# A change to a kernel

A Trainium2 kernel in Tile for eight cores. Each change is traced through the code before it is run; then its result is given, and at the end why.

## The inputs

From the reference program:

~~~python
D_MODEL = 1024
BATCH = 1
SEQ = 1024
DEPTH = 1
N_SB_HEADS = 8
SB_HEAD_DIM = 64
SB_WIDTH = N_SB_HEADS * SB_HEAD_DIM
POOL_WINDOWS = (2, 4, 8, 16)
N_POOL_GROUPS = len(POOL_WINDOWS)
POOL_GROUP_DIM = 128
POOL_WIDTH = N_POOL_GROUPS * POOL_GROUP_DIM
MIX_WIDTH = SB_WIDTH + POOL_WIDTH
IN_PROJ_WIDTH = 3 * SB_WIDTH + POOL_WIDTH
Q_BLOCK = 128
N_EXPERT_GROUPS = 4
EXPERTS_PER_GROUP = 4
N_EXPERTS = N_EXPERT_GROUPS * EXPERTS_PER_GROUP
TOP_K_IN_GROUP = 2
EXPERT_HIDDEN = 512
DEEPNORM_ALPHA = (2.0 * DEPTH) ** 0.25
DEEPNORM_BETA = (8.0 * DEPTH) ** -0.25
LN_EPS = 1e-5
N_MOD = 6
kernel_name = "hybrid_stickbreak_pool_hmoe_deepnorm_adaln"
_drawn_inputs = setup_float32
def setup_float32(seed: int = 0) -> dict:
    key = jax.random.key(0)
    ks = jax.random.split(key, 20)
    f32 = jnp.float32
    n = lambda k, shape, s: jax.random.normal(k, shape, f32) * s
    d = D_MODEL
    w_in = n(ks[4], (DEPTH, d, IN_PROJ_WIDTH), d ** -0.5)
    v_cols = jnp.zeros((IN_PROJ_WIDTH,), f32).at[2 * SB_WIDTH:3 * SB_WIDTH].set(1.0)
    w_in = w_in * (1.0 + (DEEPNORM_BETA - 1.0) * v_cols)
    return {
        "x": n(ks[0], (BATCH, SEQ, d), 1.0),
        "c": n(ks[1], (BATCH, d), 1.0),
        "w_ada": n(ks[2], (DEPTH, d, N_MOD * d), 0.1 * d ** -0.5),
        "b_ada": n(ks[3], (DEPTH, N_MOD * d), 0.01),
        "w_in": w_in,
        "w_pool": n(ks[5], (DEPTH, N_POOL_GROUPS, POOL_GROUP_DIM, POOL_GROUP_DIM), POOL_GROUP_DIM ** -0.5),
        "pool_scale": 1.0 + n(ks[6], (DEPTH, POOL_WIDTH), 0.05),
        "w_out": n(ks[7], (DEPTH, MIX_WIDTH, d), DEEPNORM_BETA * MIX_WIDTH ** -0.5),
        "ln1_g": 1.0 + n(ks[8], (DEPTH, d), 0.02),
        "ln1_b": n(ks[9], (DEPTH, d), 0.02),
        "w_router_group": n(ks[10], (DEPTH, d, N_EXPERT_GROUPS), d ** -0.5),
        "b_router_group": n(ks[11], (DEPTH, N_EXPERT_GROUPS), 0.01),
        "w_router_expert": n(ks[12], (DEPTH, d, N_EXPERTS), d ** -0.5),
        "b_router_expert": n(ks[13], (DEPTH, N_EXPERTS), 0.01),
        "w_gate": n(ks[14], (DEPTH, N_EXPERTS, d, EXPERT_HIDDEN), d ** -0.5),
        "w_up": n(ks[15], (DEPTH, N_EXPERTS, d, EXPERT_HIDDEN), DEEPNORM_BETA * d ** -0.5),
        "w_down": n(ks[16], (DEPTH, N_EXPERTS, EXPERT_HIDDEN, d), DEEPNORM_BETA * EXPERT_HIDDEN ** -0.5),
        "ln2_g": 1.0 + n(ks[17], (DEPTH, d), 0.02),
        "ln2_b": n(ks[18], (DEPTH, d), 0.02),
    }
def setup_float32(seed=0):
    import zlib
    import numpy as np
    out = dict(_drawn_inputs(seed))
    spreads = {}
    factors = {'b_ada': 6.167,
     'pool_scale': 3.402,
     'ln1_g': 24.574,
     'ln1_b': 23.372,
     'b_router_group': 200.0,
     'b_router_expert': 200.0,
     'ln2_g': 23.757,
     'ln2_b': 23.998,
     'w_router_expert': 19.226,
     'w_router_group': 6.523,
     'w_gate': 5.814,
     'w_up': 5.431,
     'w_down': 5.434}
    for name, (base, spread) in spreads.items():
        noise = np.random.default_rng([zlib.crc32(name.encode()), seed]).standard_normal(out[name].shape)
        drawn = base * np.exp(spread * noise) if base else spread * noise
        out[name] = __import__('jax').numpy.asarray(drawn.astype(out[name].dtype))
    for name, factor in factors.items():
        out[name] = (out[name] * factor).astype(out[name].dtype)
    return out
def setup_inputs():
    return {k: jnp.asarray(v).astype(jnp.bfloat16) for k, v in setup_float32(0).items()}
~~~

## The kernel

This version passes the check below.

~~~python
import numpy as np
import concourse.bass as bass
from concourse import mybir
F32 = mybir.dt.float32
F16 = mybir.dt.float16
BF = mybir.dt.bfloat16
U32 = mybir.dt.uint32
ACT = mybir.ActivationFunctionType
OP = mybir.AluOpType
AX = mybir.AxisListType
ALPHA = 2.0 ** 0.25
EPS = 1e-5
GROUPS = [list(range(8))]
CAP = 40
def input_shard_spec():
    ax = ("core_a", "core_b", "hbm")
    return {
        "x": (None, ax, None),
        "c": (None, ax),
        "w_ada": (None, ax, None),
    }
def _pool_consts():
    b = np.zeros((4, 128, 3, 128), np.float32)
    for g, w in enumerate((2, 4, 8, 16)):
        for t in range(128):
            for s in range(128):
                if 0 <= t - s < w:
                    b[g, s, 0, t] = 1.0 / w
                    b[g, s, 2, t] = 1.0 / min(t + 1, w)
                if 0 <= t + 128 - s < w:
                    b[g, s, 1, t] = 1.0 / w
            b[g, t, 0, t] -= 1.0
            b[g, t, 2, t] -= 1.0
    return b.astype(np.float16)
def kernel(tc, ins, outs):
    from contextlib import ExitStack
    nc = tc.nc
    V, S, T, G, SY = nc.vector, nc.scalar, nc.tensor, nc.gpsimd, nc.sync
    pid = nc.partition_id()
    idx = np.arange(128)
    poolc = nc.inline_tensor(_pool_consts(), name="poolc")
    tri_np = np.zeros((128, 5, 128), np.float16)
    tri_np[:, 0, :] = -1.0 * (idx[:, None] >= idx[None, :])
    tri_np[:, 1, :] = -1.0
    tri_np[:, 2, :] = np.eye(128)
    tri_np[:, 3, :] = (idx[:, None] <= idx[None, :])
    tri_np[:, 4, :] = -30000.0 * (idx[:, None] >= idx[None, :])
    tric = nc.inline_tensor(tri_np, name="tric")
    eyec = nc.inline_tensor(np.eye(128, dtype=np.float32), name="eyec")
    iotac = nc.inline_tensor(np.tile(np.arange(1, CAP + 1, dtype=np.float16)[None, :], (128, 16)), name="iotac")
    misc_np = np.zeros((128, 16), np.float32)
    misc_np[:, 0:16] = np.arange(16)[None, :]
    miscc = nc.inline_tensor(misc_np, name="miscc")
    with ExitStack() as ctx:
        ep = ctx.enter_context
        cst = ep(tc.tile_pool(name="cst", bufs=1))
        wk = ep(tc.tile_pool(name="wk", bufs=2))
        wka = ep(tc.tile_pool(name="wka", bufs=4))
        big = ep(tc.tile_pool(name="big", bufs=1))
        psA = ep(tc.tile_pool(name="psA", bufs=6, space=bass.MemoryType.PSUM))
        psO = ep(tc.tile_pool(name="psO", bufs=2, space=bass.MemoryType.PSUM))
        def pst(name, shape=(128, 512), dt=F32):
            return psA.tile(list(shape), dt, name=name, tag="a")
        xo = big.tile([128, 1024], BF, name="xo")
        SY.dma_start(out=xo[:], in_=ins["x"][0])
        tri = cst.tile([128, 5, 128], F16, name="tri")
        S.dma_start(out=tri[:], in_=tric[:, :, :])
        cT = cst.tile([128, 1], BF, name="cT")
        S.dma_start(out=cT[:], in_=ins["c"].rearrange("a p -> p a"))
        wada = big.tile([128, 6144], BF, name="wada", tag="sp")
        SY.dma_start(out=wada[:, 0:2048], in_=ins["w_ada"][0, :, 0:2048])
        bad = cst.tile([48, 128], BF, name="bad")
        S.dma_start(out=bad[:], in_=ins["b_ada"].rearrange("a (t p) -> (a t) p", p=128))
        win = big.tile([128, 8, 4, 64], BF, name="win", tag="win")
        wsrc = ins["w_in"][0].rearrange("(k p) (s c) -> p k s c", p=128, c=512)
        for s in range(4):
            SY.dma_start(out=win[:, :, s, :], in_=wsrc[:, :, s, bass.ds(pid * 64, 64)])
        ident16 = tri[:, 2, :]
        idb = cst.tile([128, 128], BF, name="idb")
        G.tensor_copy(idb[:], ident16)
        half = cst.tile([128, 8], F32, name="half")
        G.memset(half[:], -0.5)
        warm = cst.tile([128, 8], F32, name="warm")
        G.memset(warm[:], 1.0)
        G.tensor_tensor(warm[:, 0:1], warm[:, 0:1], half[:, 0:1], OP.pow)
        def stats(srcs, nm, eps):
            s6 = cst.tile([128, len(srcs), 6], F32, name=nm + "s")
            mvx = cst.tile([128, 2], F32, name=nm + "m")
            rr = cst.tile([128, 1], F32, name=nm + "r")
            for h, a in enumerate(srcs):
                V.bn_stats(s6[:, h, :], a)
            V.bn_aggr(mvx[:], s6[:])
            V.tensor_scalar(rr[:], mvx[:, 1:2], eps, None, OP.add)
            G.tensor_tensor(rr[:], rr[:], half[:, 0:1], OP.pow)
            return mvx[:, 0:1], rr[:, 0:1]
        mu0, rr0 = stats([xo[:, 0:512], xo[:, 512:1024]], "l0", EPS)
        xn = big.tile([128, 1024], F16, name="xn", tag="xn")
        xT = big.tile([128, 8, 128], F16, name="xT", tag="xT")
        xg = [big.tile([128, 8, 4, 128], F16, name="xg%d" % h, tag="xg%d" % h) for h in range(2)]
        for h in range(2):
            V.tensor_scalar(xn[:, h * 512:(h + 1) * 512], xo[:, h * 512:(h + 1) * 512], mu0, rr0, OP.subtract, OP.mult)
            pt = pst("pt", (128, 4, 128), F16)
            for i in range(4):
                k = h * 4 + i
                T.transpose(pt[:, i, :], xn[:, k * 128:(k + 1) * 128], ident16)
            (S.copy if h else V.tensor_copy)(xT[:, h * 4:(h + 1) * 4], pt[:])
        cs = cst.tile([128, 1], F16, name="cs")
        S.activation(cs[:], cT[:], ACT.Silu)
        pbd = pst("pbd", (128, 48), BF)
        T.transpose(pbd[:], bad[:], idb[0:48, 0:48])
        bsc = cst.tile([128, 48], F32, name="bsc")
        V.tensor_scalar(bsc[:], pbd[:], 0.125, None, OP.mult)
        mym = cst.tile([128, 48], F32, name="mym")
        modA = cst.tile([128, 8, 16], F32, name="modA")
        modB = cst.tile([128, 8, 32], F32, name="modB")
        mp = cst.tile([128, 48], F32, name="mp")
        def matvec(t0, t1):
            pm = pst("pm")
            for t in range(t0, t1):
                T.matmul(pm[:, t:t + 1], wada[:, t * 128:(t + 1) * 128], cs[:, 0:1], start=True, stop=True)
            V.tensor_tensor(mym[:, t0:t1], pm[:, t0:t1], bsc[:, t0:t1], OP.add)
        wbot = big.tile([128, 4, 1024], BF, name="wbot")
        wtop = big.tile([128, 4, 1024], BF, name="wtop", tag="wt")
        wpl = cst.tile([64, 8, 128], BF, name="wpl")
        psc = cst.tile([128, 4], BF, name="psc")
        psc32 = cst.tile([128, 4], F32, name="psc32")
        lnr = big.tile([128, 4, 1024], BF, name="lnr")
        bm = cst.tile([128, 3, 128], F16, name="bm")
        with tc.collective(replica_groups=GROUPS, shared_outs=[xg[0][:], xg[1][:], modA[:]], sems=3) as cc:
            rA, r0, r1 = cc.sems
            matvec(0, 16)
            iA = cc.remote_dma_broadcast_einops(modA[:], mym[:, 0:16], remote_sem=rA, repeat="R p f -> S p R f")
            i0 = cc.remote_dma_broadcast_einops(xg[0][:].rearrange("p r k t -> p r (k t)"), xT[:, 0:4].rearrange("p k t -> p (k t)"), remote_sem=r0, repeat="R p f -> S p R f")
            i1 = cc.remote_dma_broadcast_einops(xg[1][:].rearrange("p r k t -> p r (k t)"), xT[:, 4:8].rearrange("p k t -> p (k t)"), remote_sem=r1, repeat="R p f -> S p R f")
            cc.wait_inc(rA, iA, acquire=[modA[:]])
            for t in (wada[0:1, 2048:2049], wbot[0:1, 0, 0:1], wtop[:, 0, 0:1], lnr[:, 0, 0:1], wpl[0:1, 0, 0:1], bm[0:1, 0, 0:1]):
                G.tensor_copy(t, modA[0:t.shape[0], 0, 0:1])
            SY.dma_start(out=wada[:, 2048:], in_=ins["w_ada"][0, :, 2048:])
            SY.dma_start(out=bm[:], in_=poolc[bass.ds(pid // 2, 1), :, :, :].rearrange("o p a b -> p (o a) b"))
            SY.dma_start(out=wpl[:], in_=ins["w_pool"][0].rearrange("g (h c) e -> c (g h) e", c=64))
            SY.dma_start(out=psc[:], in_=ins["pool_scale"].rearrange("a (g e) -> e (a g)", e=128))
            SY.dma_start(out=wbot[:], in_=ins["w_out"][0, 512:1024, :].rearrange("(g p) n -> p g n", p=128))
            for r in range(8):
                SY.dma_start(out=wtop[16 * r:16 * r + 16], in_=ins["w_out"][0, 64 * r:64 * r + 64, :].rearrange("(h q) n -> q h n", q=16))
            V.tensor_reduce(mp[:, 0:16], modA[:].rearrange("p r t -> p t r"), AX.X, OP.add)
            cc.wait_inc(r0, i0, acquire=[xg[0][:]])
            cc.wait_inc(r1, i1, acquire=[xg[1][:]])
        V.tensor_scalar(mp[:, 8:16], mp[:, 8:16], 1.0, None, OP.add)
        sh16 = cst.tile([128, 8], F16, name="sh16")
        V.tensor_copy(sh16[:], mp[:, 0:8])
        sc1 = mp[:, 8:16]
        ws = big.tile([128, 8, 256], F16, name="ws", tag="ws")
        for k in range(8):
            if k % 3 < 2:
                V.tensor_scalar(ws[:, k], win[:, k].rearrange("p s c -> p (s c)"), sc1[:, k:k + 1], None, OP.mult)
            else:
                S.activation(ws[:, k], win[:, k].rearrange("p s c -> p (s c)"), ACT.Copy, scale=sc1[:, k:k + 1])
        pb = pst("pb")
        for j in range(2):
            for k in range(8):
                T.matmul(pb[:, j:j + 1], win[:, k, 2 * j:2 * j + 2, :].rearrange("p s c -> p (s c)"), sh16[:, k:k + 1], start=(k == 0), stop=(k == 7))
        bqk = cst.tile([128, 2], F32, name="bqk")
        V.tensor_copy(bqk[:], pb[:, 0:2])
        S.activation(warm[:, 1:2], warm[:, 0:1], ACT.Softplus)
        def keep_warm(n, lhsT, rhs):
            pwm = pst("pwm")
            for i in range(n):
                T.matmul(pwm[:], lhsT, rhs, start=True, stop=True)
        keep_warm(10, ws[:, 0, 0:128], xn[:, 0:512])
        qT = big.tile([128, 1024], F16, name="qT")
        G.memset(qT[64:128], 0.0)
        kT = big.tile([128, 1024], F16, name="kT")
        G.memset(kT[64:128], 0.0)
        pq = [pst("pq%d" % h) for h in range(2)]
        for kh in range(2):
            for h in range(2):
                for i in range(4):
                    k = kh * 4 + i
                    T.matmul(pq[h][:], ws[:, k, 0:128], xg[kh][:, 4 * h:4 * h + 4, i, :], start=(k == 0), stop=(k == 7))
        for h in range(2):
            V.tensor_scalar(qT[0:64, h * 512:(h + 1) * 512], pq[h][0:64], bqk[0:64, 0:1], 0.125, OP.add, OP.mult)
            S.activation(kT[0:64, h * 512:(h + 1) * 512], pq[h][64:128], ACT.Identity, bias=bqk[64:128, 0:1])
        vp = big.tile([128, 8, 128], F16, name="vp")
        vpT = big.tile([128, 1024], F16, name="vpT")
        def proj_vp(h):
            pv = pst("pv")
            for k in range(8):
                T.matmul(pv[:], ws[:, k, 128:256], xg[k // 4][:, 4 * h:4 * h + 4, k % 4, :], start=(k == 0), stop=(k == 7))
            V.tensor_scalar(vpT[:, h * 512:(h + 1) * 512], pv[:], bqk[:, 1:2], None, OP.add)
        def turn_vp(h):
            pt = pst("ptv", (128, 4, 128), F16)
            for i in range(4):
                T.transpose(pt[:, i, :], vpT[:, h * 512 + i * 128:h * 512 + (i + 1) * 128], ident16)
            V.tensor_copy(vp[:, h * 4:(h + 1) * 4, :], pt[:])
        spt = big.tile([128, 4608], F16, name="spt", tag="sp")
        sst = big.tile([128, 3584], F16, name="sst", tag="ss")
        offs, n0 = {}, 0
        for h in range(2):
            for kb in range(4 * h + 4):
                offs[kb, h] = n0 - max(kb * 128, h * 512)
                n0 += (h + 1) * 512 - max(kb * 128, h * 512)
        offs2, n0 = {}, 0
        for h in range(2):
            for kb in range(4 * h + 3):
                a = max((kb + 1) * 128, h * 512)
                offs2[kb, h] = n0 - a
                n0 += (h + 1) * 512 - a
        def sp(kb, h, a, e):
            o = offs[kb, h]
            return spt[:, o + a:o + e]
        def ss(kb, h, a, e):
            o = offs2[kb, h]
            return sst[:, o + a:o + e]
        def rng(kb, h):
            lo = kb * 128
            return lo, max(lo, h * 512), (h + 1) * 512
        def logits(pz, kb, h, last):
            lo, a, e = rng(kb, h)
            o = h * 512
            dg = lo >= h * 512
            T.matmul(pz[:, a - o:], kT[:, lo:lo + 128], qT[:, a:e], start=True, stop=(last and not dg))
            if dg:
                T.matmul(pz[:, a - o:a - o + 128], ident16, tri[:, 4, :], start=False, stop=last)
        def soft(h, kbs):
            for kb in kbs:
                lo, a, e = rng(kb, h)
                pz = pst("pz")
                logits(pz, kb, h, True)
                S.activation(sp(kb, h, a, e), pz[:, a - h * 512:], ACT.Softplus)
                if kb > 0:
                    if lo >= h * 512:
                        V.tensor_copy(ss(kb - 1, h, a, a + 128), sp(kb, h, a, a + 128))
                        if a + 128 < e:
                            V.tensor_tensor(ss(kb - 1, h, a + 128, e), ss(kb, h, a + 128, e), sp(kb, h, a + 128, e), OP.add)
                    else:
                        V.tensor_tensor(ss(kb - 1, h, a, e), ss(kb, h, a, e), sp(kb, h, a, e), OP.add)
        po = [psO.tile([128, 512], F32, name="po%d" % h, tag="o") for h in range(2)]
        def weights(h, kb):
            o = h * 512
            lo, a, e = rng(kb, h)
            pz = pst("pz2")
            logits(pz, kb, h, False)
            a2 = a + 128 if lo >= o else a
            T.matmul(pz[:, a - o:], tri[:, 0, :], sp(kb, h, a, e), start=False, stop=(a2 >= e))
            if a2 < e:
                T.matmul(pz[:, a2 - o:], tri[:, 1, :], ss(kb, h, a2, e), start=False, stop=True)
            at = wka.tile([128, 512], F16, name="at")
            S.activation(at[:, a - o:], pz[:, a - o:], ACT.Exp)
            return h, kb, at
        def values(h, kb, at):
            o = h * 512
            lo, a, e = rng(kb, h)
            T.matmul(po[h][:, a - o:], vp[:, kb, :], at[:, a - o:], start=(kb == 0), stop=(kb == 4 * h + 3))
        snd = big.tile([64, 8, 128], F16, name="snd", tag="xT")
        sndp = big.tile([64, 8, 128], F16, name="sndp")
        def pool(h):
            pp = pst("pp")
            for i in range(4):
                b = h * 4 + i
                o = pp[0:64, i * 128:(i + 1) * 128]
                if b == 0:
                    T.matmul(o, vp[:, 0, 64:128], bm[:, 2, :], start=True, stop=True)
                else:
                    T.matmul(o, vp[:, b, 64:128], bm[:, 0, :], start=True, stop=False)
                    T.matmul(o, vp[:, b - 1, 64:128], bm[:, 1, :], start=False, stop=True)
            V.tensor_copy(sndp[:, h * 4:(h + 1) * 4].rearrange("p s t -> p (s t)"), pp[0:64])
        wr = cst.tile([128, 8, 20], BF, name="wr")
        br = cst.tile([128, 20], BF, name="br")
        iot = cst.tile([128, 16, CAP], F16, name="iot")
        msc = cst.tile([128, 16], F32, name="msc")
        eye32 = cst.tile([128, 128], F32, name="eye32")
        wg = big.tile([128, 2, 8, 512], BF, name="wg", tag="wg")
        wu = big.tile([128, 2, 8, 512], BF, name="wu")
        wd = big.tile([128, 2, 4, 1024], BF, name="wd")
        SY.dma_start(out=wr[:, :, 0:4], in_=ins["w_router_group"][0].rearrange("(k p) n -> p k n", p=128))
        SY.dma_start(out=wr[:, :, 4:20], in_=ins["w_router_expert"][0].rearrange("(k p) n -> p k n", p=128))
        SY.dma_start(out=br[:, 0:4], in_=ins["b_router_group"][0:1, :].to_broadcast([128, 4]))
        SY.dma_start(out=br[:, 4:20], in_=ins["b_router_expert"][0:1, :].to_broadcast([128, 16]))
        SY.dma_start(out=iot[:].rearrange("p a b -> p (a b)"), in_=iotac[:, :])
        SY.dma_start(out=msc[:], in_=miscc[:, :])
        SY.dma_start(out=eye32[:], in_=eyec[:, :])
        for t in (wg[0:1, 0, 0, 0:1], wu[0:1, 0, 0, 0:1], wd[0:1, 0, 0, 0:1]):
            G.tensor_copy(t, modA[0:1, 0, 0:1])
        for j, n in enumerate(("ln1_g", "ln1_b", "ln2_g", "ln2_b")):
            SY.dma_start(out=lnr[:, j, :], in_=ins[n][0:1, :].to_broadcast([128, 1024]))
        def load_expert(x):
            SY.dma_start(out=wg[:, x], in_=ins["w_gate"][0, bass.ds(pid + 8 * x, 1)].rearrange("o (k p) n -> p (o k) n", p=128))
            SY.dma_start(out=wu[:, x], in_=ins["w_up"][0, bass.ds(pid + 8 * x, 1)].rearrange("o (k p) n -> p (o k) n", p=128))
            SY.dma_start(out=wd[:, x], in_=ins["w_down"][0, bass.ds(pid + 8 * x, 1)].rearrange("o (k p) n -> p (o k) n", p=128))
        load_expert(0)
        G.tensor_copy(psc32[:], psc[:])
        soft(0, (3, 2, 1, 0))
        with tc.collective(replica_groups=GROUPS, shared_outs=[modB[:]], sems=1) as cc:
            (rB,) = cc.sems
            matvec(16, 48)
            iB = cc.remote_dma_broadcast_einops(modB[:], mym[:, 16:48], remote_sem=rB, repeat="R p f -> S p R f")
            cc.wait_inc(rB, iB, acquire=[modB[:]])
        proj_vp(0)
        soft(1, (7, 6, 5, 4))
        turn_vp(0)
        proj_vp(1)
        soft(1, (3, 2))
        turn_vp(1)
        soft(1, (1, 0))
        V.tensor_reduce(mp[:, 16:48], modB[:].rearrange("p r t -> p t r"), AX.X, OP.add)
        V.tensor_scalar(mp[:, 16:24], mp[:, 16:24], 1.0, None, OP.add)
        V.tensor_scalar(mp[:, 32:48], mp[:, 32:48], 1.0, None, OP.add)
        gt1, sh2, sc2, gt2 = [mp[:, 8 * s:8 * s + 8] for s in (2, 3, 4, 5)]
        grow = big.tile([128, 2, 1024], F16, name="grow")
        g16 = cst.tile([128, 16], F16, name="g16")
        V.tensor_scalar(g16[:, 0:8], gt1, 1.0 / ALPHA, None, OP.mult)
        V.tensor_scalar(g16[:, 8:16], gt2, 1.0 / ALPHA, None, OP.mult)
        def build_grow(j):
            for h in range(2):
                pg = pst("pg")
                for i in range(4):
                    k = j * 8 + h * 4 + i
                    T.matmul(pg[:, i * 128:(i + 1) * 128], g16[:, k:k + 1].to_broadcast([128, 128]), ident16, start=True, stop=True)
                V.tensor_copy(grow[:, j, h * 512:(h + 1) * 512], pg[:])
        wbg = big.tile([128, 4, 1024], F16, name="wbg", tag="wbg")
        wtg = big.tile([128, 4, 1024], F16, name="wtg")
        wr32 = cst.tile([128, 8, 20], F32, name="wr32")
        wrm = cst.tile([128, 8, 24], F32, name="wrm")
        brr = cst.tile([128, 24], F32, name="brr")
        csum = cst.tile([128, 24], F32, name="csum")
        ones = cst.tile([128, 1], F32, name="ones")
        G.memset(wrm[:], 0.0)
        G.memset(brr[:], -3.0e38)
        G.memset(ones[:], 1.0)
        def build_router():
            V.tensor_copy(wr32[:], wr[:])
            V.tensor_tensor(wrm[:, :, 0:4], wr32[:, :, 0:4], sc2.unsqueeze(2).to_broadcast([128, 8, 4]), OP.mult)
            V.tensor_tensor(wrm[:, :, 8:24], wr32[:, :, 4:20], sc2.unsqueeze(2).to_broadcast([128, 8, 16]), OP.mult)
            pbr = pst("pbr", (128, 64))
            for k in range(8):
                T.matmul(pbr[:, 0:20], sh2[:, k:k + 1].to_broadcast([128, 128]), wr32[:, k, :], start=(k == 0), stop=(k == 7))
            for k in range(8):
                T.matmul(pbr[:, 32:56], ones[:].to_broadcast([128, 128]), wrm[:, k, :], start=(k == 0), stop=(k == 7))
            V.tensor_tensor(brr[:, 0:4], pbr[:, 0:4], br[:, 0:4], OP.add)
            V.tensor_tensor(brr[:, 8:24], pbr[:, 4:20], br[:, 4:20], OP.add)
            V.tensor_copy(csum[:], pbr[:, 32:56])
        todo = [(h, kb) for h in range(2) for kb in range(4 * h + 4)]
        queue = []
        for n, (h, kb) in enumerate(todo):
            queue.append(weights(h, kb))
            if n == 1:
                pool(0)
                pool(1)
            if n == 3:
                rcvp = big.tile([64, 8, 128], F16, name="rcvp")
                with tc.collective(replica_groups=GROUPS, shared_outs=[rcvp[:]], sems=1) as cc:
                    (recv,) = cc.sems
                    inc = cc.remote_dma_broadcast_einops(rcvp[:], sndp[:], remote_sem=recv, rearrange="R p S f -> S p R f")
                    cc.wait_inc(recv, inc, acquire=[rcvp[:]])
            if n == 4:
                build_grow(0)
                V.tensor_tensor(wbg[:], wbot[:], grow[:, 0:1, :].to_broadcast([128, 4, 1024]), OP.mult)
            if len(queue) > 2:
                values(*queue.pop(0))
                if n == 5:
                    V.tensor_copy(snd[:, 0:4].rearrange("p s t -> p (s t)"), po[0][0:64])
        while queue:
            values(*queue.pop(0))
        V.tensor_tensor(wtg[:], wtop[:], grow[:, 0:1, :].to_broadcast([128, 4, 1024]), OP.mult)
        V.tensor_copy(snd[:, 4:8].rearrange("p s t -> p (s t)"), po[1][0:64])
        rcv = big.tile([128, 4, 128], F16, name="rcv")
        with tc.collective(replica_groups=GROUPS, shared_outs=[rcv[:]], sems=1) as cc:
            (recv,) = cc.sems
            inc = cc.remote_dma_broadcast_einops(rcv[:], snd[:], remote_sem=recv, rearrange="R (h q) S f -> S (R q) h f", sizes={"q": 16})
            cc.wait_inc(recv, inc, acquire=[rcv[:]])
        build_router()
        build_grow(1)
        for t in (wg[0:1, 1, 0, 0:1], wu[0:1, 1, 0, 0:1], wd[0:1, 1, 0, 0:1]):
            G.tensor_copy(t, rcv[0:1, 0, 0:1])
        load_expert(1)
        pmt = pst("pmt", (128, 4, 128))
        mT = big.tile([128, 4, 128], F16, name="mT")
        for g in range(4):
            for u in range(2):
                T.matmul(pmt[:, g, :], wpl[:, 2 * g + u, :], rcvp[:, 2 * g + u, :], start=(u == 0), stop=(u == 1))
        for g in range(4):
            V.tensor_scalar(mT[:, g, :], pmt[:, g, :], psc32[:, g:g + 1], None, OP.mult)
        pmix = [pst("pmix") for h in range(2)]
        for h in range(2):
            sl = slice(h * 512, (h + 1) * 512)
            T.matmul(pmix[h][:], idb[:], xo[:, sl], start=True, stop=False)
            for g in range(4):
                T.matmul(pmix[h][:], mT[:, g, :], wbg[:, g, sl], start=False, stop=False)
        for h in range(2):
            sl = slice(h * 512, (h + 1) * 512)
            for r in range(4):
                T.matmul(pmix[h][:], rcv[:, r, :], wtg[:, r, sl], start=False, stop=(r == 3))
        mu, rr = stats([pmix[0][:], pmix[1][:]], "l1", EPS / ALPHA ** 2)
        x1 = big.tile([128, 1024], F32, name="x1", tag="win")
        for h in range(2):
            sl = slice(h * 512, (h + 1) * 512)
            V.scalar_tensor_tensor(x1[:, sl], pmix[h][:], mu, lnr[:, 0, sl], OP.subtract, OP.mult)
            V.scalar_tensor_tensor(x1[:, sl], x1[:, sl], rr, lnr[:, 1, sl], OP.mult, OP.add)
        xnT = big.tile([128, 8, 128], F32, name="xnT", tag="ws")
        pl = psO.tile([128, 512], F32, name="pl", tag="o")
        for h in range(2):
            sl = slice(h * 512, (h + 1) * 512)
            pt = pst("ptr", (128, 4, 128))
            for i in range(4):
                k = h * 4 + i
                T.transpose(pt[:, i, :], x1[:, k * 128:(k + 1) * 128], eye32[:])
            S.copy(xnT[:, h * 4:(h + 1) * 4], pt[:])
            for i in range(4):
                k = h * 4 + i
                T.matmul(pl[:, 0:24], xnT[:, k, :], wrm[:, k, :], start=(k == 0), stop=(k == 7))
        mu2, rr2 = stats([x1[:, 0:512], x1[:, 512:1024]], "l2", EPS)
        xn16 = big.tile([128, 1024], F16, name="xn16", tag="xn")
        nmr = cst.tile([128, 1], F32, name="nmr")
        V.scalar_tensor_tensor(nmr[:], mu2, -1.0, rr2, OP.mult, OP.mult)
        for h in range(2):
            sl = slice(h * 512, (h + 1) * 512)
            S.activation(xn16[:, sl], x1[:, sl], ACT.Identity, bias=nmr[:], scale=rr2)
        lgt = cst.tile([128, 24], F32, name="lgt")
        lg = cst.tile([128, 24], F32, name="lg")
        V.scalar_tensor_tensor(lgt[:], csum[:], nmr[:, 0:1], brr[:], OP.mult, OP.add)
        V.scalar_tensor_tensor(lg[:], pl[:, 0:24], rr2, lgt[:], OP.mult, OP.add)
        gm = cst.tile([128, 4], F32, name="gm")
        gs = cst.tile([128, 8], F32, name="gs")
        g8 = lg[:, 0:8]
        gv = cst.tile([128, 8], F32, name="gv")
        gi = cst.tile([128, 8], U32, name="gi")
        V.max(gv[:], g8)
        V.max_index(gi[:], gv[:], g8)
        V.tensor_scalar(gs[:, 1:2], gv[:, 0:1], -1.0, None, OP.mult)
        S.activation(gm[:], lg[:, 0:4], ACT.Exp, bias=gs[:, 1:2], accum_out=gs[:, 2:3])
        gif = cst.tile([128, 8], F32, name="gif")
        V.tensor_copy(gif[:], gi[:])
        pen = cst.tile([128, 4], F32, name="pen")
        V.tensor_scalar(pen[:], msc[:, 0:4], gif[:, 0:1], -3.0e38, OP.not_equal, OP.mult)
        em = cst.tile([128, 16], F32, name="em")
        V.tensor_tensor(em[:].rearrange("p (g j) -> p g j", g=4), lg[:, 8:24].rearrange("p (g j) -> p g j", g=4), pen[:].unsqueeze(2).to_broadcast([128, 4, 4]), OP.add)
        ev = cst.tile([128, 8], F32, name="ev")
        ei = cst.tile([128, 8], U32, name="ei")
        V.max(ev[:], em[:])
        V.max_index(ei[:], ev[:], em[:])
        eif = cst.tile([128, 8], F32, name="eif")
        V.tensor_copy(eif[:], ei[:])
        c1 = cst.tile([128, 16], F32, name="c1")
        c2 = cst.tile([128, 16], F32, name="c2")
        sel = cst.tile([128, 16], F16, name="sel")
        V.tensor_scalar(c1[:], msc[:, 0:16], eif[:, 0:1], None, OP.is_equal)
        V.tensor_scalar(c2[:], msc[:, 0:16], eif[:, 1:2], None, OP.is_equal)
        V.tensor_tensor(sel[:], c1[:], c2[:], OP.add)
        prk = pst("prk", (128, 16))
        T.matmul(prk[:], tri[:, 3, :], sel[:], start=True, stop=True)
        rk = cst.tile([128, 16], F16, name="rk")
        V.tensor_tensor(rk[:], prk[:], sel[:], OP.mult)
        oh = big.tile([128, 16, CAP], F16, name="oh")
        for x in range(2):
            V.tensor_tensor(oh[:, 8 * x:8 * x + 8], iot[:, 0:8], rk[:, 8 * x:8 * x + 8].unsqueeze(2).to_broadcast([128, 8, CAP]), OP.is_equal)
        eSt = big.tile([128, 2, 8, 8, CAP], F16, name="eS", tag="wt")
        eS = [eSt[:, x] for x in range(2)]
        eR = [big.tile([128, 8, 8, CAP], F16, name="eR%d" % x, tag="xg%d" % x) for x in range(2)]
        NS = 8 * CAP
        GR = ((0, 16), (16, 16), (32, 8))
        yr = big.tile([128, 2, 3, 1024], BF, name="yr", tag="sp")
        with tc.collective(replica_groups=GROUPS, shared_outs=[eR[0][:], eR[1][:]], sems=2) as cc:
            incs = []
            for x in range(2):
                for k in range(8):
                    pe = pst("pe", (128, 8, CAP))
                    T.matmul(pe[:], xn16[:, k * 128:(k + 1) * 128], oh[:, 8 * x:8 * x + 8, :], start=True, stop=True)
                    if k % 2:
                        V.tensor_scalar(eSt[:, x, :, k, :], pe[:], sc2[:, k:k + 1], sh2[:, k:k + 1], OP.mult, OP.add)
                    else:
                        S.activation(eSt[:, x, :, k, :], pe[:], ACT.Identity, bias=sh2[:, k:k + 1], scale=sc2[:, k:k + 1])
                incs.append(cc.remote_dma_broadcast_einops(eR[x][:].rearrange("p r k j -> p r (k j)"), eSt[:, x].rearrange("p r k j -> p r (k j)"), remote_sem=cc.sems[x], rearrange="R p S f -> S p R f"))
            for x in range(2):
                cc.wait_inc(cc.sems[x], incs[x], acquire=[eR[x][:]])
        d2 = cst.tile([128, 4], F32, name="d2")
        V.tensor_tensor(d2[:, 0:1], ev[:, 1:2], ev[:, 0:1], OP.subtract)
        S.activation(d2[:, 1:2], d2[:, 0:1], ACT.Exp)
        V.tensor_scalar(d2[:, 2:3], d2[:, 1:2], 1.0, gs[:, 2:3], OP.add, OP.mult)
        w12 = cst.tile([128, 2], F32, name="w12")
        V.reciprocal(w12[:, 0:1], d2[:, 2:3])
        V.tensor_tensor(w12[:, 1:2], w12[:, 0:1], d2[:, 1:2], OP.mult)
        wsel = cst.tile([128, 16], F16, name="wsel")
        V.tensor_scalar(c1[:], c1[:], w12[:, 0:1], None, OP.mult)
        V.scalar_tensor_tensor(wsel[:], c2[:], w12[:, 1:2], c1[:], OP.mult, OP.add)
        ohw = big.tile([128, 2, CAP, 8], F16, name="ohw")
        for x in range(2):
            G.tensor_tensor(ohw[:, x].rearrange("p j s -> p s j"), oh[:, 8 * x:8 * x + 8], wsel[:, 8 * x:8 * x + 8].unsqueeze(2).to_broadcast([128, 8, CAP]), OP.mult)
        WT = big.tile([128, 2, 3, 128], F16, name="WT")
        with tc.collective(replica_groups=GROUPS, shared_outs=[yr[:]], sems=6) as cc:
            incs = []
            for x in range(2):
                hT = big.tile([128, 4, CAP, 8], BF, name="hT%d" % x)
                for m in range(4):
                    pgt = pst("pgt", (128, 8, CAP))
                    pup = pst("pup", (128, 8, CAP))
                    for k in range(8):
                        T.matmul(pgt[:], wg[:, x, k, m * 128:(m + 1) * 128], eR[x][:, :, k, :], start=(k == 0), stop=(k == 7))
                    for k in range(8):
                        T.matmul(pup[:], wu[:, x, k, m * 128:(m + 1) * 128], eR[x][:, :, k, :], start=(k == 0), stop=(k == 7))
                    sg = wk.tile([128, 8, CAP], F32, name="sg")
                    S.activation(sg[:], pgt[:], ACT.Silu)
                    V.tensor_tensor(hT[:, m].rearrange("p j r -> p r j"), sg[:], pup[:], OP.mult)
                for g, (j0, q) in enumerate(GR):
                    M = 8 * q
                    ye = wk.tile([128, 1024], BF, name="ye%d" % g)
                    for h in range(2):
                        py = pst("py")
                        for m in range(4):
                            T.matmul(py[0:M], hT[:, m, j0:j0 + q, :].rearrange("p j r -> p (j r)"), wd[:, x, m, h * 512:(h + 1) * 512], start=(m == 0), stop=(m == 3))
                        V.tensor_tensor(ye[0:M, h * 512:(h + 1) * 512], py[0:M], grow[0:M, 1, h * 512:(h + 1) * 512], OP.mult)
                    incs.append(cc.remote_dma_broadcast_einops(yr[0:M, x, g, :], ye[0:M, :], remote_sem=cc.sems[x * 3 + g], rearrange="R (q S) f -> S (q R) f", sizes={"q": q}))
                    pw = pst("pwt", (128, 128), F16)
                    T.transpose(pw[0:M], ohw[:, x, j0:j0 + q, :].rearrange("p j s -> p (j s)"), ident16)
                    S.copy(WT[0:M, x, g, :], pw[0:M])
            for i in range(6):
                M = 8 * GR[i % 3][1]
                cc.wait_inc(cc.sems[i], incs[i], acquire=[yr[0:M, i // 3, i % 3, :]])
        eyex = cst.tile([128, 128], F32, name="eyex")
        G.tensor_copy(eyex[:, 0:1], eSt[:, 1, 0, 0, 0:1])
        G.tensor_copy(eyex[:], eye32[:])
        pc = [psO.tile([128, 512], F32, name="pc%d" % h, tag="o") for h in range(2)]
        for h in range(2):
            sl = slice(h * 512, (h + 1) * 512)
            T.matmul(pc[h][:], eyex[:], x1[:, sl], start=True, stop=False)
        for x in range(2):
            for g in range(3):
                M = 8 * GR[g][1]
                for h in range(2):
                    sl = slice(h * 512, (h + 1) * 512)
                    T.matmul(pc[h][:], WT[0:M, x, g, :], yr[0:M, x, g, sl], start=False, stop=(x == 1 and g == 2))
        mu3, rr3 = stats([pc[0][:], pc[1][:]], "l3", EPS / ALPHA ** 2)
        ob = big.tile([128, 1024], BF, name="ob")
        t2 = big.tile([128, 1024], F32, name="t2", tag="ss")
        for h in range(2):
            sl = slice(h * 512, (h + 1) * 512)
            V.scalar_tensor_tensor(t2[:, sl], pc[h][:], mu3, lnr[:, 2, sl], OP.subtract, OP.mult)
            V.scalar_tensor_tensor(ob[:, sl], t2[:, sl], rr3, lnr[:, 3, sl], OP.mult, OP.add)
        oa = big.tile([128, 8, 1024], BF, name="oa", tag="wg")
        with tc.collective(replica_groups=GROUPS, shared_outs=[oa[:]], sems=1) as cc:
            (recv,) = cc.sems
            inc = cc.remote_dma_broadcast_einops(oa[:], ob[:], remote_sem=recv, repeat="R p f -> S p R f")
            cc.wait_inc(recv, inc, acquire=[oa[:]])
        SY.dma_start(out=outs[0][0].rearrange("(r p) f -> p r f", p=128), in_=oa[:])
~~~

## The check

Each version is built for the chip and then run in the instruction-level simulator with its race detector on. The run must end, and the outputs must be finite and agree with the reference within bounds. A version can fail by a data race, a semaphore race, a deadlock, NaN or inf, wrong values, a read of memory that it has not written, or a refusal by the build. The simulator fills memory that was never written with NaN and refuses most reads of bytes that still belong to an earlier tile. Tile gives a tile its slot at its first write; tiles of one tag take their slots in the order in which the code first writes them, while other ready work may be reordered; a deadlock over slots is found when the kernel is built. The race detector takes semaphore waits and drains, with what follows from them, as order. Queue order serves between TensorE's matmuls and transposes, except in the row-tile case below; on another engine it does not order a compute instruction's write after an earlier compute instruction's read, whatever the distance. It also counts as data races, when nothing orders them, two engines on one PSUM bank and 32-partition quadrant, reads included; two matmuls from different row tiles of one tiling mode into one bank and quadrant; and two Pool instructions in which different Q7 cores both read or both write the same 16 partitions, the cores being counted from each operand's start partition. A wait on an engine's compute instruction covers its earlier compute instructions. Most reads of SBUF or PSUM bytes last written under another tensor's name are refused, padding included.

## Change 1, to the kernel above

~~~diff
--- before.py
+++ after.py
@@ -1,6 +1,7 @@
 import numpy as np
 import concourse.bass as bass
 from concourse import mybir
+from concourse.libnrt import TRN2_NUM_CORES_PER_NODE, PhysicalAddress, get_dma_mask_from_physical, logical_to_physical_core_id
 F32 = mybir.dt.float32
 F16 = mybir.dt.float16
 BF = mybir.dt.bfloat16
@@ -12,6 +13,10 @@
 EPS = 1e-5
 GROUPS = [list(range(8))]
 CAP = 40
+def _to_rank0(logical, node):
+    me = logical_to_physical_core_id(logical, node, trn_type="TRN2")
+    dst = logical_to_physical_core_id(logical - logical % 8, node, trn_type="TRN2")
+    return me, dst, get_dma_mask_from_physical(me, dst)
 def input_shard_spec():
     ax = ("core_a", "core_b", "hbm")
     return {
@@ -104,6 +109,10 @@
                 k = h * 4 + i
                 T.transpose(pt[:, i, :], xn[:, k * 128:(k + 1) * 128], ident16)
             (S.copy if h else V.tensor_copy)(xT[:, h * 4:(h + 1) * 4], pt[:])
+        def keep_warm(n, lhsT, rhs):
+            pwm = pst("pwm")
+            for i in range(n):
+                T.matmul(pwm[:], lhsT, rhs, start=True, stop=True)
         cs = cst.tile([128, 1], F16, name="cs")
         S.activation(cs[:], cT[:], ACT.Silu)
         pbd = pst("pbd", (128, 48), BF)
@@ -126,15 +135,26 @@
         psc32 = cst.tile([128, 4], F32, name="psc32")
         lnr = big.tile([128, 4, 1024], BF, name="lnr")
         bm = cst.tile([128, 3, 128], F16, name="bm")
+        wr = cst.tile([128, 8, 20], BF, name="wr")
+        br = cst.tile([128, 20], BF, name="br")
+        iot = cst.tile([128, 16, CAP], F16, name="iot")
+        msc = cst.tile([128, 16], F32, name="msc")
+        eye32 = cst.tile([128, 128], F32, name="eye32")
         with tc.collective(replica_groups=GROUPS, shared_outs=[xg[0][:], xg[1][:], modA[:]], sems=3) as cc:
             rA, r0, r1 = cc.sems
             matvec(0, 16)
+            keep_warm(9, ident16, tri[:, 0:4, :])
             iA = cc.remote_dma_broadcast_einops(modA[:], mym[:, 0:16], remote_sem=rA, repeat="R p f -> S p R f")
             i0 = cc.remote_dma_broadcast_einops(xg[0][:].rearrange("p r k t -> p r (k t)"), xT[:, 0:4].rearrange("p k t -> p (k t)"), remote_sem=r0, repeat="R p f -> S p R f")
             i1 = cc.remote_dma_broadcast_einops(xg[1][:].rearrange("p r k t -> p r (k t)"), xT[:, 4:8].rearrange("p k t -> p (k t)"), remote_sem=r1, repeat="R p f -> S p R f")
             cc.wait_inc(rA, iA, acquire=[modA[:]])
-            for t in (wada[0:1, 2048:2049], wbot[0:1, 0, 0:1], wtop[:, 0, 0:1], lnr[:, 0, 0:1], wpl[0:1, 0, 0:1], bm[0:1, 0, 0:1]):
-                G.tensor_copy(t, modA[0:t.shape[0], 0, 0:1])
+            for t in (wada[0:1, 2048:2049], wbot[0:1, 0, 0:1], wtop[:, 0, 0:1], lnr[:, :, 0:1], wpl[0:1, 0, 0:1], bm[0:1, 0, 0:1], psc[0:1, 0:1], wr[0:1, 0, 0:5], br[0:1, 0:5], iot[0:1, 0, 0:1], msc[0:1, 0:1], eye32[0:1, 0:1]):
+                src = modA[0:t.shape[0], 0, 0:1]
+                if t.shape[-1] == 5:
+                    src = modA[0:1, 0, 0:5]
+                if len(t.shape) == 3:
+                    src = modA[:, 0, 0:4].unsqueeze(2)
+                V.tensor_copy(t, src)
             SY.dma_start(out=wada[:, 2048:], in_=ins["w_ada"][0, :, 2048:])
             SY.dma_start(out=bm[:], in_=poolc[bass.ds(pid // 2, 1), :, :, :].rearrange("o p a b -> p (o a) b"))
             SY.dma_start(out=wpl[:], in_=ins["w_pool"][0].rearrange("g (h c) e -> c (g h) e", c=64))
@@ -162,10 +182,6 @@
         bqk = cst.tile([128, 2], F32, name="bqk")
         V.tensor_copy(bqk[:], pb[:, 0:2])
         S.activation(warm[:, 1:2], warm[:, 0:1], ACT.Softplus)
-        def keep_warm(n, lhsT, rhs):
-            pwm = pst("pwm")
-            for i in range(n):
-                T.matmul(pwm[:], lhsT, rhs, start=True, stop=True)
         keep_warm(10, ws[:, 0, 0:128], xn[:, 0:512])
         qT = big.tile([128, 1024], F16, name="qT")
         G.memset(qT[64:128], 0.0)
@@ -264,11 +280,6 @@
                     T.matmul(o, vp[:, b, 64:128], bm[:, 0, :], start=True, stop=False)
                     T.matmul(o, vp[:, b - 1, 64:128], bm[:, 1, :], start=False, stop=True)
             V.tensor_copy(sndp[:, h * 4:(h + 1) * 4].rearrange("p s t -> p (s t)"), pp[0:64])
-        wr = cst.tile([128, 8, 20], BF, name="wr")
-        br = cst.tile([128, 20], BF, name="br")
-        iot = cst.tile([128, 16, CAP], F16, name="iot")
-        msc = cst.tile([128, 16], F32, name="msc")
-        eye32 = cst.tile([128, 128], F32, name="eye32")
         wg = big.tile([128, 2, 8, 512], BF, name="wg", tag="wg")
         wu = big.tile([128, 2, 8, 512], BF, name="wu")
         wd = big.tile([128, 2, 4, 1024], BF, name="wd")
@@ -280,7 +291,7 @@
         SY.dma_start(out=msc[:], in_=miscc[:, :])
         SY.dma_start(out=eye32[:], in_=eyec[:, :])
         for t in (wg[0:1, 0, 0, 0:1], wu[0:1, 0, 0, 0:1], wd[0:1, 0, 0, 0:1]):
-            G.tensor_copy(t, modA[0:1, 0, 0:1])
+            V.tensor_copy(t, modA[0:1, 0, 0:1])
         for j, n in enumerate(("ln1_g", "ln1_b", "ln2_g", "ln2_b")):
             SY.dma_start(out=lnr[:, j, :], in_=ins[n][0:1, :].to_broadcast([128, 1024]))
         def load_expert(x):
@@ -355,21 +366,19 @@
             if n == 4:
                 build_grow(0)
                 V.tensor_tensor(wbg[:], wbot[:], grow[:, 0:1, :].to_broadcast([128, 4, 1024]), OP.mult)
+                V.tensor_tensor(wtg[:], wtop[:], grow[:, 0:1, :].to_broadcast([128, 4, 1024]), OP.mult)
             if len(queue) > 2:
                 values(*queue.pop(0))
-                if n == 5:
-                    V.tensor_copy(snd[:, 0:4].rearrange("p s t -> p (s t)"), po[0][0:64])
         while queue:
             values(*queue.pop(0))
-        V.tensor_tensor(wtg[:], wtop[:], grow[:, 0:1, :].to_broadcast([128, 4, 1024]), OP.mult)
-        V.tensor_copy(snd[:, 4:8].rearrange("p s t -> p (s t)"), po[1][0:64])
+        S.copy(snd[:, 0:4].rearrange("p s t -> p (s t)"), po[0][0:64])
+        V.tensor_copy(snd[:, 4:6].rearrange("p s t -> p (s t)"), po[1][0:64, 0:256])
+        S.copy(snd[:, 6:8].rearrange("p s t -> p (s t)"), po[1][0:64, 256:512])
         rcv = big.tile([128, 4, 128], F16, name="rcv")
         with tc.collective(replica_groups=GROUPS, shared_outs=[rcv[:]], sems=1) as cc:
             (recv,) = cc.sems
             inc = cc.remote_dma_broadcast_einops(rcv[:], snd[:], remote_sem=recv, rearrange="R (h q) S f -> S (R q) h f", sizes={"q": 16})
             cc.wait_inc(recv, inc, acquire=[rcv[:]])
-        build_router()
-        build_grow(1)
         for t in (wg[0:1, 1, 0, 0:1], wu[0:1, 1, 0, 0:1], wd[0:1, 1, 0, 0:1]):
             G.tensor_copy(t, rcv[0:1, 0, 0:1])
         load_expert(1)
@@ -379,7 +388,7 @@
             for u in range(2):
                 T.matmul(pmt[:, g, :], wpl[:, 2 * g + u, :], rcvp[:, 2 * g + u, :], start=(u == 0), stop=(u == 1))
         for g in range(4):
-            V.tensor_scalar(mT[:, g, :], pmt[:, g, :], psc32[:, g:g + 1], None, OP.mult)
+            S.activation(mT[:, g, :], pmt[:, g, :], ACT.Copy, scale=psc32[:, g:g + 1])
         pmix = [pst("pmix") for h in range(2)]
         for h in range(2):
             sl = slice(h * 512, (h + 1) * 512)
@@ -390,6 +399,7 @@
             sl = slice(h * 512, (h + 1) * 512)
             for r in range(4):
                 T.matmul(pmix[h][:], rcv[:, r, :], wtg[:, r, sl], start=False, stop=(r == 3))
+        build_router()
         mu, rr = stats([pmix[0][:], pmix[1][:]], "l1", EPS / ALPHA ** 2)
         x1 = big.tile([128, 1024], F32, name="x1", tag="win")
         for h in range(2):
@@ -485,6 +495,7 @@
         ohw = big.tile([128, 2, CAP, 8], F16, name="ohw")
         for x in range(2):
             G.tensor_tensor(ohw[:, x].rearrange("p j s -> p s j"), oh[:, 8 * x:8 * x + 8], wsel[:, 8 * x:8 * x + 8].unsqueeze(2).to_broadcast([128, 8, CAP]), OP.mult)
+        build_grow(1)
         WT = big.tile([128, 2, 3, 128], F16, name="WT")
         with tc.collective(replica_groups=GROUPS, shared_outs=[yr[:]], sems=6) as cc:
             incs = []
@@ -529,15 +540,28 @@
                     sl = slice(h * 512, (h + 1) * 512)
                     T.matmul(pc[h][:], WT[0:M, x, g, :], yr[0:M, x, g, sl], start=False, stop=(x == 1 and g == 2))
         mu3, rr3 = stats([pc[0][:], pc[1][:]], "l3", EPS / ALPHA ** 2)
-        ob = big.tile([128, 1024], BF, name="ob")
-        t2 = big.tile([128, 1024], F32, name="t2", tag="ss")
-        for h in range(2):
-            sl = slice(h * 512, (h + 1) * 512)
-            V.scalar_tensor_tensor(t2[:, sl], pc[h][:], mu3, lnr[:, 2, sl], OP.subtract, OP.mult)
-            V.scalar_tensor_tensor(ob[:, sl], t2[:, sl], rr3, lnr[:, 3, sl], OP.mult, OP.add)
-        oa = big.tile([128, 8, 1024], BF, name="oa", tag="wg")
-        with tc.collective(replica_groups=GROUPS, shared_outs=[oa[:]], sems=1) as cc:
-            (recv,) = cc.sems
-            inc = cc.remote_dma_broadcast_einops(oa[:], ob[:], remote_sem=recv, repeat="R p f -> S p R f")
-            cc.wait_inc(recv, inc, acquire=[oa[:]])
-        SY.dma_start(out=outs[0][0].rearrange("(r p) f -> p r f", p=128), in_=oa[:])
+        nm3 = cst.tile([128, 1], F32, name="nm3")
+        V.scalar_tensor_tensor(nm3[:], mu3, -1.0, rr3, OP.mult, OP.mult)
+        ob = big.tile([128, 2, 512], BF, name="ob")
+        t2 = big.tile([128, 2, 512], F16, name="t2", tag="ss")
+        for h in range(2):
+            sl = slice(h * 512, (h + 1) * 512)
+            S.activation(t2[:, h], pc[h][:], ACT.Identity, bias=nm3[:], scale=rr3)
+            V.tensor_tensor(t2[:, h], t2[:, h], lnr[:, 2, sl], OP.mult)
+            V.tensor_tensor(ob[:, h], t2[:, h], lnr[:, 3, sl], OP.add)
+        oa = big.tile([128, 2, 8, 512], BF, name="oa", tag="wg")
+        node = TRN2_NUM_CORES_PER_NODE
+        same = all(_to_rank0(k, 0) == _to_rank0(k, 1) for k in range(node))
+        with tc.collective(replica_groups=GROUPS, shared_outs=[oa[:]], sems=2) as cc:
+            for arm in tc.SwitchCoreId([mybir.EngineType.Pool, mybir.EngineType.SP], n=node if same else 4 * node):
+                r = arm.logical % 8
+                first = arm.logical - r
+                me, dst, mask = _to_rank0(arm.logical, arm.node_id_4)
+                pa = PhysicalAddress.from_phys(dst)
+                for h in range(2):
+                    cc.remote_dma(oa[:, h, r, :], ob[:, h, :], remote_sem=cc.sems[h], pid=pa.pnc, routing_id=pa.rid, dma_engine_mask=mask)
+                if r == 0:
+                    total = sum(bin(_to_rank0(first + k, arm.node_id_4)[2]).count("1") for k in range(8))
+                    for h in range(2):
+                        cc.wait_inc(cc.sems[h], total, acquire=[oa[:, h]])
+                        SY.dma_start(out=outs[0][0, :, h * 512:(h + 1) * 512].rearrange("(r p) f -> p r f", p=128), in_=oa[:, h])
~~~

### Trace

1. Hunks in order.
- `concourse.libnrt` import and `_to_rank0`: host-side Python giving source core, destination core and DMA mask.
- `keep_warm` is defined earlier; a new `keep_warm(9, ident16, tri[:, 0:4, :])` takes one psA slot of tag "a".
- Tile calls for `wr`, `br`, `iot`, `msc`, `eye32` move up.
- The touch loop goes from Pool to Vector, adding `psc`, `wr`, `br`, `iot`, `msc`, `eye32` and all four rows of `lnr`.
- The `wg`/`wu`/`wd` touches for expert 0 go to Vector.
- `wtg` is built at n == 4; the `snd` copies follow the loop, on Scalar and Vector, from `po[0]` and `po[1]`.
- `mT` moves to Scalar. `build_router` moves after the pmix matmuls, `build_grow(1)` after `ohw`.
- The tail has `nm3`, F16 `t2` (tag "ss"), `ob` as [128,2,512] and `oa` as [128,2,8,512] (tag "wg"). The final broadcast becomes a gather to rank 0, two semaphores, inside `SwitchCoreId`.

2. Early `keep_warm`. `pwm` is [128,512] F32, one bank; the rhs has 4 × 128 = 512 columns and the lhsT is 128 × 128, both F16. `tri` is wholly loaded by `S.dma_start(out=tri[:]...)`. First writes of tag "a" now run pt, pt, pbd, pm, pwm, then pb. Each earlier tile has a reader that does not depend on a later slot: `xT` copies, `bsc`, `mym`. `pwm` is written by TensorE alone with start=True, so nothing accumulates. No slot cycle.

3. Touch loop shapes. `wada[0:1, 2048:2049]` is (1,1) with source `modA[0:1, 0, 0:1]`. `wtop[:, 0, 0:1]` is (128,1) with source (128,1). `lnr[:, :, 0:1]` is (128,4,1); its length of 3 selects `modA[:, 0, 0:4].unsqueeze(2)`, also (128,4,1). `wr[0:1, 0, 0:5]` and `br[0:1, 0:5]` are (1,5) with `modA[0:1, 0, 0:5]`. `eye32[0:1, 0:1]` is (1,1). No shape falls into the wrong branch: no other last dimension is 5.

4. Are these touches overwritten? `wr` columns 0:4 and 4:20 are loaded by two DMAs, and 0:5 overlaps both; `br` is alike. `lnr` is loaded row by row, each row's column 0 included. `psc`, `iot`, `msc`, `eye32`, `bm`, `wpl`, `wbot`, `wtop` and the second part of `wada` are loaded whole. Each DMA is a write after a tracked Vector write, so Tile gives it a wait. `wada` column 2048 lies outside `wada[:, 0:2048]`, which `matvec(0, 16)` reads. Values are untouched.

5. Could Vector, now waiting on `modA`, block what the peers need? The sends need `mym[:, 0:16]` and `xT`, written by earlier Vector and Scalar instructions. The old code already had Vector wait on `modA` for `V.tensor_reduce(mp[:, 0:16]...)`. Nothing sent by iA, i0 or i1 depends on a touch. For expert 0 the Vector touches read the same `modA`, long since acquired. No cycle.

6. `wtg` at n == 4. It reads `wtop` (loaded), `grow[:, 0:1]` (just built by `build_grow(0)`) and writes its own tag. `eSt`, next on tag "wt", is first written much later, after the reads are released. Same instruction and operands as before.

7. `snd` copies. `po[0]` has its last matmul at kb == 3 of h = 0, `po[1]` at kb == 7 of h = 1. `S.copy` reads `po[0]`; then Vector reads `po[1][0:64, 0:256]` and Scalar `po[1][0:64, 256:512]`. Do the last two collide? They share one bank and quadrants 0 and 1, and the Trainium skill's PSUM page says that read against read on different engines collides too, even at disjoint columns. Tile's bank tracker, however, serializes any same-bank pair of two engines within one tensor, and both accesses are of the tensor `po1`. They get a wait instead of overlapping. The three writes cover slots 0:4, 4:6 and 6:8, all of `snd`. Its predecessor on tag "xT" was read by sends awaited long ago, and the first write is now later than before. The "o" slots pass to `pl` after the `po[0]` copy; `pl` feeds nothing that the copy needs.

8. `mT` on Scalar: Copy with a [128,1] F32 scale, PSUM in, F16 SBUF out; `psc32` is written by Pool before. `pmt` is one tensor, so matmuls and reads are serialized by bank.

9. `build_router` order. First writes of "a" are now pmt, pmix, pmix, pbr, ptr, ptr: six slots. `pmix` is released by the stats and `x1` Vector instructions, which come after the router's Vector work; the router needs only pbr, a fourth slot. `wrm`, `brr` and `csum` are written before the `pl` matmuls and `lgt` that read them. Closed.

10. `build_grow(1)`. `g16[:, 8:16]` is written before the attention loop. The two `pg` tiles come after the sixteen `pe` tiles, each `pe` freed by its eS evacuation; `grow[:, 1]` is first read in the `ye` product, which follows. Closed.

11. Tail arithmetic. `nm3` = -mu3·rr3, so Identity with scale rr3 and bias nm3 gives (pc - mu3)·rr3, then times gain, plus bias: the same function. The normalized values are a few units and the gain about 24, so F16 stays near a hundred, with finer rounding than the BF output. `pc` is read by Vector in `bn_stats` before rr3 exists, and Scalar's read needs rr3. Mixed F16 × BF operands already occur in `wbg`. `t2` needs 2048 bytes in the "ss" slot of 7168; `oa` needs 16384 bytes, equal to `wg`.

12. Gather. Each core sends `ob[:, h, :]`, [128,512], to `oa[:, h, r, :]` on the group's first core; r = 0..7 gives disjoint slots, and core 0 sends to itself. Semaphores: h = 0 uses sems[0], h = 1 sems[1], one wait each on rank 0 for the sum of eight mask counts. The sum runs over `first + k`, exactly the eight senders and each once, with the same function that made their masks. The skill says each participating engine posts +1 on the completion semaphore, which agrees with counting mask bits provided every masked engine takes part; the `remote_dma` body is not printed. An intermediate count cannot satisfy a wait for the full sum. Other cores receive no data here and have no `wait_inc` in their arms, so no `wait_inc` is left unmet there.

13. Is `oa` safe to receive? On rank 0 its slot held `wg`, last read by the expert matmuls. `shared_outs=[oa[:]]` stays on the collective, which covers the release before senders start. `SY.dma_start` reads `oa[:, h]` only after `wait_inc` with `acquire=[oa[:, h]]`; other cores never read their `oa`. Both engines used in the arms, Pool and SP, are in the `SwitchCoreId` list.

14. Output on cores 1 to 7 is no longer written. The two DMAs on rank 0 cover columns 0:512 and 512:1024 of all 1024 rows. Whether the check reads every core's copy is left out here. The machinery looks built for a result taken from rank 0, but the printed lines do not settle it.

15. Weighing. No step found a certain fault. The riskiest new accesses are the rank-0 sends, closed by the per-half `wait_inc` over the summed mask counts, and the split read of `po[1]`, closed by Tile's same-bank serialization. The remaining doubt is output ownership and the unprinted switch and remote-DMA bodies. The forecast is a pass.

Verdict before the run: it passes the check (chance of passing: 72 in 100).

### Result

The version passed the check.

## Why change 1 passed

A near version read memory that it had not written, or went out of bounds:

~~~text
concourse.bass_interp.WorkerFailure: Worker process crashed during simulation: 2 (exit code 1), 3 (exit code 1), 4 (exit code 1), 5 (exit code 1), 6 (exit code 1), 7 (exit code 1), 8 (exit code 1)
Worker 2 raised RuntimeError: Attempt to read data for sbuf tensor oa_1181 (id: 137) accessed memory that's potentially conflicting with
- wg_329 (line 283, id: 51)
(The other workers' errors are in this exception's `raised`, and on stderr.)
~~~

From that version to this one:

~~~diff
--- before.py
+++ after.py
@@ -554,5 +554,5 @@
         same = all(_to_rank0(k, 0) == _to_rank0(k, 1) for k in range(node))
         with tc.collective(replica_groups=GROUPS, shared_outs=[oa[:]], sems=2) as cc:
-            for arm in tc.SwitchCoreId([mybir.EngineType.Pool], n=node if same else 4 * node):
+            for arm in tc.SwitchCoreId([mybir.EngineType.Pool, mybir.EngineType.SP], n=node if same else 4 * node):
                 r = arm.logical % 8
                 first = arm.logical - r
@@ -565,4 +565,3 @@
                     for h in range(2):
                         cc.wait_inc(cc.sems[h], total, acquire=[oa[:, h]])
-        for h in range(2):
-            SY.dma_start(out=outs[0][0, :, h * 512:(h + 1) * 512].rearrange("(r p) f -> p r f", p=128), in_=oa[:, h])
+                        SY.dma_start(out=outs[0][0, :, h * 512:(h + 1) * 512].rearrange("(r p) f -> p r f", p=128), in_=oa[:, h])
~~~

The easiest place to break is the final read of `oa`. `cc.remote_dma(oa[:, h, r, :], ob[:, h, :], ...)` sends every half to rank 0 only, so on ranks 1 to 7 nothing writes `oa`. Its slot, tag "wg", last held `wg` there. The line that keeps it right is `if r == 0:`, under which both `cc.wait_inc(cc.sems[h], total, acquire=[oa[:, h]])` and the output `SY.dma_start` now stand, with `mybir.EngineType.SP` added to the `SwitchCoreId` list.

The near version issued that DMA after the join, on all cores. A read after the join waits for the largest count that any arm declares, and the join raises the count of the other arms to it. On ranks 1 to 7 that wait was therefore met without any data arriving, and the DMA went on to read `oa`. Seven workers, 2 to 8, crashed. Worker 2's message names the pair: a read of `oa_1181` over memory conflicting with `wg_329`. The seven are likely ranks 1 to 7, rank 0 being worker 1. The rule, from the check and the message, is that most reads of SBUF or PSUM bytes last written under another tensor's name are refused.

On rank 0, `cc.wait_inc` executes nothing itself: it declares the count, and each DMA, a later read in the same arm of the `oa[:, h]` named in `acquire=`, waits for `total`. That is summed over the eight senders' masks by the same `_to_rank0` that gives each its `dma_engine_mask`. Slots r = 0 to 7 of both halves fill all of `oa`, and the two DMAs cover columns 0:512 and 512:1024.

On a chip. No chip run of this version is shown, and a pass in the simulator leaves that open.

The trace in hindsight. The forecast was right. Step 13 decided it: "other cores never read their `oa`", with the DMA ordered by `acquire=[oa[:, h]]`. Step 15 ranked the sends and the split `po[1]` read above that placement, which the near version's run shows to be the fragile point.



Step 12 rested on the unprinted `remote_dma` body for the count per masked engine, and step 13 on what `shared_outs` does before senders start. The pass settles, for the simulator, that the summed mask counts match and that the check accepts output written by rank 0 alone, the doubt left open in step 14.

To carry over. When a broadcast to all cores becomes a gather to one, and the receive buffer takes an earlier tile's slot and nothing writes it on the other cores, check that every read of the receive buffer, the output DMA included, stands in the arm of the core that receives, because on the others the slot still holds an earlier tile of its tag.
